# A change to a kernel

A Trainium2 kernel in Tile for eight cores. Each change is traced through the code before it is run; then its result is given, and at the end why.

## The inputs

From the reference program:

~~~python
D_MODEL = 1024
BATCH = 1
SEQ = 2048
DEPTH = 1
MIX_WIDTH = D_MODEL
HG_HEADS = 4
HG_DK = 128
HG_DV = 128
HG_KEY_WIDTH = HG_HEADS * HG_DK
HG_VAL_WIDTH = HG_HEADS * HG_DV
HG_CHUNK = 64
ATT_HEADS = 8
ATT_KV_HEADS = 2
ATT_GROUP = ATT_HEADS // ATT_KV_HEADS
ATT_HD = 64
ATT_Q_WIDTH = ATT_HEADS * ATT_HD
ATT_KV_WIDTH = ATT_KV_HEADS * ATT_HD
WINDOW = 128
ATT_BLOCK = 128
HG_COLS = 2 * HG_KEY_WIDTH + 2 * HG_VAL_WIDTH
ATT_COLS = ATT_Q_WIDTH + 2 * ATT_KV_WIDTH
IN_COLS = HG_COLS + ATT_COLS
D_FF = 2816
CONV_W = 3
EPS = 1e-6
kernel_name = "hymba_hgrn2_swa_sink_convffn"
_drawn_inputs = setup_float32
def setup_float32(seed: int = 0) -> dict:
    key = jax.random.key(0)
    ks = jax.random.split(key, 16)
    f32 = jnp.float32
    nrm = lambda k, shape, s: jax.random.normal(k, shape, f32) * s
    return {
        "x": jax.random.normal(ks[0], (BATCH, SEQ, D_MODEL), f32),
        "norm_mix_w": 1.0 + nrm(ks[1], (DEPTH, D_MODEL), 0.02),
        "w_in": nrm(ks[2], (DEPTH, D_MODEL, IN_COLS), D_MODEL ** -0.5),
        "b_attn": nrm(ks[3], (DEPTH, ATT_COLS), 0.02),
        "lb_logits": nrm(ks[4], (DEPTH + 1, HG_KEY_WIDTH), 0.1),
        "hg_norm_w": 1.0 + nrm(ks[5], (DEPTH, HG_DV), 0.02),
        "sinks": nrm(ks[6], (DEPTH, ATT_HEADS), 0.5),
        "w_out": nrm(ks[7], (DEPTH, MIX_WIDTH, D_MODEL), MIX_WIDTH ** -0.5),
        "norm_ffn_w": 1.0 + nrm(ks[8], (DEPTH, D_MODEL), 0.02),
        "w_gate": nrm(ks[9], (DEPTH, D_MODEL, D_FF), D_MODEL ** -0.5),
        "w_up": nrm(ks[10], (DEPTH, D_MODEL, D_FF), D_MODEL ** -0.5),
        "conv_w": nrm(ks[11], (DEPTH, CONV_W, D_FF), CONV_W ** -0.5),
        "conv_b": nrm(ks[12], (DEPTH, D_FF), 0.02),
        "w_down": nrm(ks[13], (DEPTH, D_FF, D_MODEL), D_FF ** -0.5),
        "final_norm_w": 1.0 + nrm(ks[14], (D_MODEL,), 0.02),
    }
def setup_float32(seed=0):
    import zlib
    import numpy as np
    out = dict(_drawn_inputs(seed))
    spreads = {}
    factors = {'norm_mix_w': 2.805,
     'b_attn': 12.252,
     'hg_norm_w': 5.616,
     'sinks': 64.0,
     'norm_ffn_w': 4.266,
     'conv_b': 5.941,
     'final_norm_w': 23.56}
    for name, (base, spread) in spreads.items():
        noise = np.random.default_rng([zlib.crc32(name.encode()), seed]).standard_normal(out[name].shape)
        drawn = base * np.exp(spread * noise) if base else spread * noise
        out[name] = __import__('jax').numpy.asarray(drawn.astype(out[name].dtype))
    for name, factor in factors.items():
        out[name] = (out[name] * factor).astype(out[name].dtype)
    return out
def setup_inputs():
    return {k: jnp.asarray(v).astype(jnp.bfloat16) for k, v in setup_float32(0).items()}
~~~

## The kernel

This version passes the check below. Parts that the changes do not touch are left out, as marked.

~~~python
import numpy as np
import concourse.bass as bass
import concourse.tile as tile
from concourse import mybir
from concourse.libnrt import PhysicalAddress, get_dma_mask_from_physical, logical_to_physical_core_id
from concourse.masks import make_identity
F32 = mybir.dt.float32
BF = mybir.dt.bfloat16
U16 = mybir.dt.uint16
AF = mybir.ActivationFunctionType
OP = mybir.AluOpType
AX = mybir.AxisListType
P = 128
D = 1024
KO = 8
FF = 2816
NFT = 22
EPS = 1e-6
NEG = -1e30
GROUPS = [list(range(8))]
def input_shard_spec():
    return {"x": (None, ("core_a", "core_b", "hbm"), None)}
def kernel(tc, ins, outs):
    nc = tc.nc
    from contextlib import ExitStack
    with ExitStack() as es:
        es.enter_context(tc.manual_schedule())
        build(tc, nc, ins, outs, es)
def build(tc, nc, ins, outs, es):
# ... lines 30 to 32 left out
    V, S, G, T = nc.vector, nc.scalar, nc.gpsimd, nc.tensor
# ... lines 34 to 43 left out
    def mmt(name):
        return mm.tile([P, 512], F32, name=name, tag="mm")
    def trt(name):
        return tr.tile([P, 1024], BF, name=name, tag="tr")
# ... lines 48 to 53 left out
    def wdma(dst, src, eng=None, depth=2):
        d = (eng or nc.sync).dma_start(dst, src)
        if len(paced) >= depth:
            tc.add_manual_dep(d.ins, paced[-depth].name,
                              mybir.DependencyInfo(mybir.DependencyClass.Sync, mybir.DependencyReason.DATA),
                              reason="pace")
        paced.append(d.ins)
    def wtile(name, tag, k=KO, n=512):
        return wpool.tile([P, k, n], BF, name=name, tag=tag)
    R_LB, R_BA = 0, 8
    NA = 14
    zrow = const.tile([P, 512], BF, name="zrow")
    V.memset(zrow[:], 0.0)
    wm = mmt("warm")
    def warm(n):
        for _ in range(n):
            T.matmul(wm[:], lhsT=zrow[:, 0:P], rhs=zrow[:], start=True, stop=True)
    warm(9)
    parA = const.tile([32, P], BF, name="parA")
    ba = ins["b_attn"][0]
    parN = const.tile([8, P], BF, name="parN")
# ... lines 75 to 77 left out
    for t in range(2):
        xt = keep.tile([P, D], BF, name=f"xt{t}")
# ... lines 80 to 89 left out
    ident = const.tile([P, P], BF, name="ident")
    make_identity(nc, ident[:])
    epsb = const.tile([P, 1], F32, name="epsb")
    V.memset(epsb[:], EPS)
    tab = np.zeros((8, 24), np.float32)
    for c in range(8):
        tab[c, :8] = (np.arange(8) < c).astype(np.float32)
        tab[c, 8] = 1.0 if c > 0 else 0.0
        tab[c, 9] = 0.0 if c > 0 else NEG
        tab[c, 16:24] = np.where(np.arange(8) < c, 0.0, NEG)
    tabd = nc.inline_tensor(tab, name="coretab")
    seg = const.tile([P, 2, 256], BF, name="seg")
    seg8 = const.tile([P, 4, 8], F32, name="seg8")
    cmask = const.tile([P, 512], BF, name="cmask")
    G.memset(cmask[:], 1.0)
    mP = const.tile([P, 2, P], BF, name="mP")
# ... lines 106 to 110 left out
    ct = const.tile([P, 24], F32, name="ct")
    G.dma_start(ct[:], tabd[bass.ds(pid, 1), :].broadcast_to([P, 24]))
    R_NF, R_CW, R_CB, R_HN = 0, 8, 74, 96
    NB = 97
    bvb = const.tile([P, P], BF, name="bvb")
    G.dma_start(bvb[:], ba[640:768].unsqueeze(0).broadcast_to([P, P]))
    sink = const.tile([P, 8], BF, name="sink")
    G.dma_start(sink[:], ins["sinks"][:, :].broadcast_to([P, 8]))
    parB = const.tile([P, P], BF, name="parB")
# ... lines 120 to 124 left out
    for t in range(2):
        sc = act.tile([P, 512], BF, name=f"sc{t}")
        G.memset(sc[:], 0.0)
        scs.append(sc)
    allst = act.tile([P, 8, 520], U16, name="allst")
    allkv = act.tile([P, 8, 256], BF, name="allkv")
    va = act.tile([P, 3, 2, 65], BF, name="va")
    V.memset(va[:, :, :, 64:65], 1.0)
    colls = ExitStack()
    cc1 = colls.enter_context(tc.collective(replica_groups=GROUPS, shared_outs=[allst[:], allkv[:]], sems=2))
    w_kv = wtile("w_kv", "h", KO, 256)
    wdma(w_kv[:], w_in[:, :, 2560:2816])
    w_aqn = wtile("w_aqn", "s9")
    wdma(w_aqn[:], w_in[:, :, 2048:2560])
    w_aq = wpool.tile([P, KO, 4, 2, 64], BF, name="w_aq", tag="s3")
# ... lines 140 to 151 left out
    def fchunk(lst, src, name, c, tag):
        n = min(512, FF - c * 512)
        t_ = wtile(f"{name}{c}", tag, KO, n)
        lst.append(t_)
        for a in range(2):
            wdma(t_[:, a * 4:a * 4 + 4, :], src[:, a * 4:a * 4 + 4, c * 512:c * 512 + n])
# ... lines 158 to 160 left out
    def rsqrt(dst, ssum, n, tag):
        ln = small.tile([P, dst.shape[1]], F32, name=f"ln_{tag}")
        S.activation(ln[:], ssum, AF.Ln, scale=1.0 / n, bias=epsb[:])
        S.activation(dst, ln[:], AF.Exp, scale=-0.5)
    uT = act.tile([P, KO, 256], BF, name="uT")
    invx, xns, xps = {}, {}, {}
    CA = 576
    def xstat(i):
        sa = small.tile([P, 1], F32, name=f"ssa{i}")
        sb = small.tile([P, 1], F32, name=f"ssb{i}")
        ja = rot.tile([P, D], BF, name="junk", tag="e", bufs=3)
        S.activation(ja[:, 0:CA], xtiles[i][:, 0:CA], AF.Square, accum_out=sa[:])
        jb = rot.tile([P, D], BF, name="junk", tag="pts", bufs=2)
        V.tensor_tensor_reduce(jb[:, CA:D], xtiles[i][:, CA:D], xtiles[i][:, CA:D], 1.0, 0.0, OP.mult, OP.add, sb[:])
        V.tensor_scalar(sb[:], sb[:], 1.0 / D, EPS, OP.mult, OP.add)
        invx[i] = small.tile([P, 1], F32, name=f"invx{i}")
        ln = small.tile([P, 1], F32, name=f"ln_x{i}")
        S.activation(ln[:], sa[:], AF.Ln, scale=1.0 / D, bias=sb[:])
        S.activation(invx[i][:], ln[:], AF.Exp, scale=-0.5)
    def xscale(i):
        xn = rot.tile([P, D], BF, name="xn", tag="xn")
        for a in range(2):
            V.tensor_scalar(xn[:, a * 512:a * 512 + 512], xtiles[i][:, a * 512:a * 512 + 512], invx[i][:], None, OP.mult)
        xns[i] = xn
    XP = {0: [(0, 2, "tr", "V"), (2, 2, "tr", "A"), (4, 2, "o_ps0", "V"), (6, 2, "o_ps1", "A")],
          1: [(0, 4, "tr", "V"), (4, 4, "tr", "A")]}
    def xtrans(i):
        for k0, n, tag, _ in XP[i]:
            tp = (tr if tag == "tr" else acc).tile([P, 1024], BF, name="xtp", tag=tag)
            for k in range(k0, k0 + n):
                T.transpose(tp[:, (k - k0) * P:(k - k0 + 1) * P], xns[i][:, k * P:(k + 1) * P], ident[:])
            xps[i, k0] = tp
    def xevac(i):
        for k0, n, _, E in XP[i]:
            if E == "A":
                for k in range(n):
                    S.activation(uT[:, k0 + k, i * P:(i + 1) * P], xps[i, k0][:, k * P:(k + 1) * P], AF.Copy,
                                 scale=pN[:, k0 + k:k0 + k + 1])
            else:
                V.tensor_tensor(uT[:, k0:k0 + n, i * P:(i + 1) * P], xps[i, k0][:, 0:n * P].rearrange("p (k t) -> p k t", k=n),
                                pN[:, k0:k0 + n].unsqueeze(2).broadcast_to([P, n, P]), OP.mult)
    pN_ps = mm.tile([P, 1024], BF, name="pN_ps", tag="mm")
    T.transpose(pN_ps[:, 0:8], parN[:], ident[0:8, 0:8])
    pN = const.tile([P, 8], F32, name="pN")
# ... lines 205 to 213 left out
    lbd = small.tile([P, 4], F32, name="lbd")
    bk8 = small.tile([P, 1], F32, name="bk8")
    pB = const.tile([P, P], F32, name="pB")
    hnw = const.tile([P, 1], F32, name="hnw")
    lbt = small.tile([P, 4], F32, name="lbt")
    cs = small.tile([P, 4], F32, name="cs")
    ncs = small.tile([P, 4], F32, name="ncs")
    omc = small.tile([P, 4], F32, name="omc")
    nsink = small.tile([P, 8], BF, name="nsink")
    def constants():
        V.tensor_tensor(lbd[:], pA[:, R_LB:R_LB + 4], pA[:, R_LB + 4:R_LB + 8], OP.subtract)
        V.tensor_scalar(bk8[:], pA[:, R_BA + 4:R_BA + 5], 0.125, None, OP.mult)
        S.activation(lbt[:], lbd[:], AF.Tanh, scale=0.5)
        V.tensor_scalar(cs[:], lbt[:], -0.25, 0.25, OP.mult, OP.add)
        V.tensor_scalar(cs[:], cs[:], 0.5 - 1.4e-5, None, OP.min)
        V.tensor_scalar(ncs[:], cs[:], -1.0, None, OP.mult)
        V.tensor_scalar(omc[:], cs[:], -1.0, 1.0, OP.mult, OP.add)
    uo = slice(0, 256)
    def projT(dst, wt, c0):
        for k in range(KO):
            T.matmul(dst, lhsT=wt[:, k, c0:c0 + P], rhs=uT[:, k, uo], start=(k == 0), stop=(k == KO - 1))
    def projN(ps, wt, c0, n, tok, stop=True):
        for k in range(KO):
            T.matmul(ps, lhsT=uT[:, k, tok], rhs=wt[:, k, c0:c0 + n], start=(k == 0), stop=(stop and k == KO - 1))
    def flat(t_):
        return t_.rearrange("p h t -> p (h t)")
    th = act.tile([P, 4, 256], F32, name="th")
    lf = act.tile([P, 4, 256], F32, name="lf")
    kk = act.tile([P, 4, 256], BF, name="kk")
    bc = lf
    bcf = flat(bc[:])
    vh = act.tile([P, 2, 512], BF, name="vh")
    qh = act.tile([P, 4, 256], BF, name="qh")
    kT = act.tile([P, 384], BF, name="kT")
    qT = act.tile([P, 4, 256], BF, name="qT")
    gs = act.tile([P, 2, 512], BF, name="gs")
    mixT = act.tile([P, KO, 256], BF, name="mixT")
    kend = act.tile([P, 4, 256], BF, name="kend")
    pay = act.tile([P, 520], U16, name="pay")
    Q16 = act.tile([P, 4, 256], BF, name="Q16")
    K16 = act.tile([P, 4, 256], BF, name="K16")
    K32 = act.tile([P, 4, 256], BF, name="K32")
    qe = act.tile([P, 4, 256], BF, name="qe")
    fps = {}
    def f_proj(g, t):
        if t == 0:
            fps[g] = mmt("f_ps")
        for a in range(2):
            for hh in range(2):
                for k in range(a * 4, a * 4 + 4):
                    T.matmul(fps[g][:, hh * 256 + t * P:hh * 256 + (t + 1) * P],
                             lhsT=w_f[:, k, (g * 2 + hh) * P:(g * 2 + hh + 1) * P], rhs=uT[:, k, t * P:(t + 1) * P],
                             start=(hh == 0 and k == 0), stop=(k == KO - 1), skip_group_check=True)
    f_proj(0, 0)
    xtrans(1)
    pA_ps = mm.tile([P, 1024], BF, name="pA_ps", tag="mm")
    T.transpose(pA_ps[:, 0:NA], parA[0:NA, :], ident[0:NA, 0:NA])
    pA = const.tile([P, 16], F32, name="pA")
# ... lines 272 to 278 left out
    def f_tanh(g):
        S.activation(th[:, g * 2:g * 2 + 2, :], fps[g][:].rearrange("p (h t) -> p h t", h=2), AF.Tanh, scale=0.5)
    def d_k(h, E):
        EN[E].tensor_scalar(kk[:, h, :], th[:, h, :], ncs[:, h:h + 1], cs[:, h:h + 1], OP.mult, OP.add)
    def d_ln(h):
        S.activation(lf[:, h, :], th[:, h, :], AF.Ln, scale=cs[:, h:h + 1], bias=omc[:, h:h + 1])
    def scan(g):
        V.tensor_tensor_scan(flat(bc[:, g * 2:g * 2 + 2, :]), flat(seg[:]), flat(lf[:, g * 2:g * 2 + 2, :]), 0.0,
                             OP.mult, OP.add)
    tk = {}
    EN = {"V": V, "P": G}
    def copy(E, dst, src):
        if E == "A":
            S.copy(dst, src)
        else:
            EN[E].tensor_copy(dst, src)
    def tsl(t):
        return slice(t * P, (t + 1) * P)
    def v_proj(t):
        tk["v", t] = mmt("v_ps")
        projN(tk["v", t][:], w_i, 0, 512, tsl(t))
    def v_ev(t, E):
        copy(E, vh[:, t, :], tk["v", t][:])
    def q_proj(g):
        ps = tk["q", g] = mmt("q_ps")
        for hh in range(2):
            projT(ps[:, hh * 256:hh * 256 + 256], w_q, (g * 2 + hh) * P)
    def q_ev(g, E):
        dst, src = qh[:, g * 2:g * 2 + 2, :], tk["q", g][:].rearrange("p (h t) -> p h t", h=2)
        if E == "A":
            S.activation(dst, src, AF.Copy, scale=128.0 ** -0.5)
        else:
            V.tensor_scalar(dst, src, 128.0 ** -0.5, None, OP.mult)
    def g_proj(t):
        tk["g", t] = mmt("g_ps")
        projN(tk["g", t][:], w_g, 0, 512, tsl(t))
    def g_act(t):
        tk["gt", t] = rot.tile([P, 512], BF, name="gt", tag="gt")
        S.activation(tk["gt", t][:], tk["g", t][:], AF.Tanh, scale=0.5)
    def g_mul(t):
        V.scalar_tensor_tensor(gs[:, t, :], tk["gt", t][:], 1.0, tk["g", t][:], OP.add, OP.mult)
    scx = act.tile([P, 512], BF, name="scx")
    kvp = scx[:, 0:256].rearrange("p (a b) -> p a b", a=2)
    def k_proj():
        ps = tk["k"] = mmt("k_ps")
        projT(ps[:, 0:256], w_kv, 0)
    def k_ev(E):
        if E == "A":
            S.activation(kT[:, P:384], tk["k"][:, 0:256], AF.Identity, scale=0.125, bias=bk8[:])
            return
        V.tensor_scalar(kT[:, P:384], tk["k"][:, 0:256], 0.125, bk8[:], OP.mult, OP.add)
    def va_proj():
        ps = tk["va"] = mmt("va_ps")
        for i in range(2):
            projN(ps[:, i * P:(i + 1) * P], w_kv, P, P, tsl(i))
    def va_ev():
        V.tensor_tensor(va[:, 1:3, :, 0:64], tk["va"][:, 0:256].rearrange("p (i c d) -> p i c d", i=2, c=2),
                        bvb[:].rearrange("p (c d) -> p c d", c=2).unsqueeze(1).broadcast_to([P, 2, 2, 64]), OP.add)
    def k_cp():
        G.tensor_copy(kvp[:, 0, :], kT[:, 256:384])
    def va_cp():
        G.tensor_copy(kvp[:, 1, :].rearrange("p (c d) -> p c d", c=2), va[:, 2, :, 0:64])
    def kv_send():
        inc = cc1.remote_dma_broadcast_einops(allkv[:], scx[:, 0:256], remote_sem=cc1.sems[0],
                                              repeat="R p f -> S p R f")
        cc1.wait_inc(cc1.sems[0], inc, acquire=[allkv[:]])
    def k_sel():
        G.tensor_copy(kT[:, 0:P].unsqueeze(1), allkv[:, bass.ds(prev, 1), 0:P])
    def va_sel():
        G.tensor_copy(va[:, 0:1, :, 0:64], allkv[:, bass.ds(prev, 1), P:256].rearrange("p r (c d) -> p r c d", c=2))
    def aq_cp(j, E):
        copy(E, w_aq[:, :, j], w_aqn[:].rearrange("p k (c j d) -> p k j c d", c=2, j=4)[:, :, j])
    def aq_proj(g):
        ps = tk["aq", g] = mmt("aq_ps")
        for hh in range(2):
            for k in range(KO):
                T.matmul(ps[:, hh * 256:hh * 256 + 256], lhsT=w_aq[:, k, g * 2 + hh].rearrange("p c d -> p (c d)"),
                         rhs=uT[:, k, uo], start=(k == 0), stop=(k == KO - 1))
    def aq_ev(g, E):
        if E == "A":
            for hh in range(2):
                j = g * 2 + hh
                S.activation(qT[:, j, :], tk["aq", g][:, hh * 256:hh * 256 + 256], AF.Identity, bias=pA[:, R_BA + j:R_BA + j + 1])
            return
        V.tensor_tensor(qT[:, g * 2:g * 2 + 2, :], tk["aq", g][:].rearrange("p (j t) -> p j t", j=2),
                        pA[:, R_BA + g * 2:R_BA + g * 2 + 2].unsqueeze(2).broadcast_to([P, 2, 256]), OP.add)
    def nsink_():
        V.tensor_scalar(nsink[:], sink[:], -1.0, None, OP.mult)
    def pb_t():
        tk["pB"] = trt("pB_ps")
        T.transpose(tk["pB"][:, 0:NB], parB[0:NB, :], ident[0:NB, 0:NB])
    def pb_ev():
        V.tensor_copy(pB[:, 0:NB], tk["pB"][:, 0:NB])
        V.tensor_scalar(hnw[:], pB[:, R_HN:R_HN + 1], 0.5, None, OP.mult)
    def ke_exp(g):
        ek = tk["ek", g] = rot.tile([P, 2, 256], BF, name="ek", tag="gt")
        for hh in range(2):
            h = g * 2 + hh
            S.activation(ek[:, hh, :], bc[:, h, :], AF.Exp, scale=-1.0, bias=bc[:, h, 255:256])
    def ke_mul(g, E):
        EN[E].tensor_tensor(kend[:, g * 2:g * 2 + 2, :], tk["ek", g][:], kk[:, g * 2:g * 2 + 2, :], OP.mult)
    def ke_T():
        ktp = tk["ktp"] = trt("ktp")
        for h in range(4):
            for t in range(2):
                T.transpose(ktp[:, (h * 2 + t) * P:(h * 2 + t + 1) * P], kend[:, h, t * P:(t + 1) * P], ident[:])
    def ke_ev(E):
        kendT = tk["kendT"] = rot.tile([P, 1024], BF, name="kendT", tag="pts")
        copy(E, kendT[:], tk["ktp"][:])
    def state():
        st_ps = tk["st"] = mmt("st_ps")
        for h in range(4):
            for t in range(2):
                T.matmul(st_ps[:, h * P:(h + 1) * P], lhsT=tk["kendT"][:, (h * 2 + t) * P:(h * 2 + t + 1) * P],
                         rhs=vh[:, t, h * P:(h + 1) * P], start=(t == 0), stop=(t == 1))
    def st_ev(E):
        copy(E, pay[:, 0:512].bitcast(BF), tk["st"][:])
    def pay_l():
        V.tensor_copy(pay[:, 512:520].bitcast(F32), bc[:, :, 255])
    def st_send():
        inc = cc1.remote_dma_broadcast_einops(allst[:], pay[:], remote_sem=cc1.sems[1], repeat="R p f -> S p R f")
        cc1.wait_inc(cc1.sems[1], inc, acquire=[allst[:]])
        colls.close()
    def blk(ap, B):
        return ap.rearrange("p (n b) -> p n b", b=B)
    def ldiff(B, E):
        bv_ = blk(bcf, B)
        d = tk["d", B] = rot.tile([P, 1024], F32, name="d", tag="d", bufs=3)
        EN[E].tensor_tensor(blk(d[:], B), bv_, bv_[:, :, B // 2 - 1:B // 2].broadcast_to([P, 1024 // B, B]), OP.subtract)
    def lexp(B):
        e = tk["e", B] = rot.tile([P, 1024], BF, name="e", tag="e", bufs=3)
        ev, dv, hB = blk(e[:], B), blk(tk["d", B][:], B), B // 2
        S.activation(ev[:, :, 0:hB], dv[:, :, 0:hB], AF.Exp, scale=-1.0)
        S.activation(ev[:, :, hB:B], dv[:, :, hB:B], AF.Exp)
    ms = {B: act.tile([P, 4, 256], BF, name=f"m{B}") for B in (64, 128, 256)}
    def lmul(B, E):
        mv, ev, hB = blk(flat(ms[B][:]), B), blk(tk["e", B][:], B), B // 2
        EN[E].tensor_tensor(mv[:, :, 0:hB], ev[:, :, 0:hB], blk(flat(kk[:]), B)[:, :, 0:hB], OP.mult)
        EN[E].tensor_tensor(mv[:, :, hB:B], ev[:, :, hB:B], blk(flat(qh[:]), B)[:, :, hB:B], OP.mult)
    K32v = blk(flat(K32[:]), 32)
    def d16_(E):
        b16 = blk(bcf, 16)
        d16 = tk["d16"] = rot.tile([P, 1024], F32, name="d16", tag="d", bufs=3)
        EN[E].tensor_tensor(blk(d16[:], 16), b16, b16[:, :, 7:8].broadcast_to([P, 64, 16]), OP.subtract)
    def d32_(E):
        b32 = blk(bcf, 32)
        dB = tk["d32"] = rot.tile([P, 32, 16], F32, name="dB", tag="d", bufs=3)
        EN[E].tensor_tensor(dB[:], b32[:, :, 0:16], b32[:, :, 23:24].broadcast_to([P, 32, 16]), OP.subtract)
    def lq_e():
        e = tk["eq"] = rot.tile([P, 1024], BF, name="eq", tag="e", bufs=3)
        S.activation(e[:], tk["d16"][:], AF.Exp)
    def lq_m(E):
        EN[E].tensor_tensor(flat(Q16[:]), tk["eq"][:], flat(qh[:]), OP.mult)
    def lk_e():
        e = tk["ek16"] = rot.tile([P, 1024], BF, name="ek16", tag="e", bufs=3)
        S.activation(e[:], tk["d16"][:], AF.Exp, scale=-1.0)
    def lk_m(E):
        EN[E].tensor_tensor(flat(K16[:]), tk["ek16"][:], flat(kk[:]), OP.mult)
    def l32_e():
        e = tk["eB"] = rot.tile([P, 32, 16], BF, name="eB", tag="e", bufs=3)
        S.activation(e[:], tk["d32"][:], AF.Exp, scale=-1.0)
    def l32_m(E):
        EN[E].tensor_tensor(K32v[:, :, 0:16], tk["eB"][:], blk(flat(kk[:]), 32)[:, :, 0:16], OP.mult)
        EN[E].tensor_copy(K32v[:, :, 16:32], blk(flat(K16[:]), 32)[:, :, 16:32])
    def fs_e():
        e = tk["eqe"] = rot.tile([P, 1024], BF, name="eqe", tag="e", bufs=3)
        S.activation(e[:], bcf, AF.Exp)
    def fs_m(E):
        EN[E].tensor_tensor(flat(qe[:]), tk["eqe"][:], flat(qh[:]), OP.mult)
    sinkv = sink[:].rearrange("p (c j) -> p c j", c=2)
    nsinkv = nsink[:].rearrange("p (c j) -> p c j", c=2)
    ons = [act.tile([P, 8, 64], BF, name=f"on{t}") for t in range(2)]
    negc = const.tile([P, P], BF, name="negc")
    pmask = const.tile([P, 512], BF, name="pmask")
    def mb0_():
        G.memset(negc[:], 0.0)
        G.tensor_scalar(negc[:], negc[:], ct[:, 9:10], None, OP.add)
        G.tensor_scalar(pmask[:], cmask[:], -1.0, 1.0, OP.mult, OP.add)
    def a_scores(t, g):
        tk["mx", t, g] = small.tile([P, 2, 2], F32, name=f"mx{t}{g}")
# ... lines 459 to 471 left out
    def a_merge(t, g, c):
        ps = tk["s", t, g, c]
        V.copy_predicated(ps[:, 256:512], mP[:].rearrange("p h k -> p (h k)").bitcast(U16), ps[:, 0:256])
    def a_max(t, g, c):
        V.tensor_reduce(tk["mx", t, g][:, c, :], tk["s", t, g, c][:, 256:512].rearrange("p (h k) -> p h k", h=2), AX.X, OP.max)
    def a_nm(t, g):
        nm = tk["nm", t, g] = small.tile([P, 2, 2], F32, name=f"nm{t}{g}")
        V.scalar_tensor_tensor(nm[:], tk["mx", t, g][:], -1.0, nsinkv[:, :, g * 2:g * 2 + 2], OP.mult, OP.min)
        es_ = tk["es", t, g] = small.tile([P, 2, 2], F32, name=f"es{t}{g}")
        V.tensor_tensor(es_[:], nm[:], sinkv[:, :, g * 2:g * 2 + 2], OP.add)
    def a_exp(t, g, c):
        if c == 0:
            tk["pe", t, g] = rot.tile([P, 2, 2, P], BF, name="pe", tag="pe")
        for jj in range(2):
            S.activation(tk["pe", t, g][:, c, jj, :], tk["s", t, g, c][:, 256 + jj * P:256 + (jj + 1) * P], AF.Exp,
                         bias=tk["nm", t, g][:, c, jj:jj + 1])
    def a_es(t, g):
        S.activation(tk["es", t, g][:], tk["es", t, g][:], AF.Exp)
    def a_T(t, g):
        pe_ = tk["pe", t, g]
        ptp = tk["ptp", t, g] = trt("ptp")
        for c in range(2):
            for jj in range(2):
                i = c * 2 + jj
                T.transpose(ptp[:, i * P:(i + 1) * P], pe_[:, c, jj, :], ident[:])
    def a_ev(t, g, E):
        tk["pl", t, g] = rot.tile([P, 512], BF, name="pl", tag="pl")
        copy(E, tk["pl", t, g][:], tk["ptp", t, g][:, 0:512])
    def a_mask(t, g, kind, E):
        if ("pts", t, g) not in tk:
            tk["pts", t, g] = rot.tile([P, 1024], BF, name="pts", tag="pts")
        dst, src = tk["pts", t, g][:, kind * 512:kind * 512 + 512], tk["pl", t, g][:]
        EN[E].tensor_tensor(dst, src, (pmask, cmask)[kind][:], OP.mult)
    def a_pv(t, g):
        pts = tk["pts", t, g]
        po = tk["po", t, g] = acc.tile([P, 2, 2, 65], F32, name="po", tag=f"o_ps{g}")
        for c in range(2):
            for jj in range(2):
                for kb in range(2):
                    i = kb * 4 + c * 2 + jj
                    T.matmul(po[:, c, jj, :], lhsT=pts[:, i * P:(i + 1) * P], rhs=va[:, t + kb, c, :], start=(kb == 0),
                             stop=(kb == 1), skip_group_check=True)
    def a_on(t, g):
        po = tk["po", t, g]
        sm = small.tile([P, 2, 2, 1], F32, name=f"sm{t}{g}")
        V.tensor_tensor(sm[:], po[:, :, :, 64:65], tk["es", t, g][:].unsqueeze(3), OP.add)
        V.reciprocal(sm[:], sm[:])
        V.tensor_tensor(ons[t][:].rearrange("p (c j) d -> p c j d", c=2)[:, :, g * 2:g * 2 + 2, :], po[:, :, :, 0:64],
                        sm[:].broadcast_to([P, 2, 2, 64]), OP.mult)
    def a_fin(t):
        tp = tk["fin", t] = trt("otp")
        onf = ons[t][:].rearrange("p h d -> p (h d)")
        for k in range(4):
            T.transpose(tp[:, k * P:(k + 1) * P], onf[:, k * P:(k + 1) * P], ident[:])
    def a_fev(t, E):
        copy(E, mixT[:, 4:8, t * P:(t + 1) * P], tk["fin", t][:, 0:512].rearrange("p (j t) -> p j t", j=4))
# ... lines 528 to 550 left out
    def h_ev(t):
        V.copy_predicated(scs[t][:], cmask[:].bitcast(U16), tk["hs", t][:])
    def x_scores():
        x_ps = tk["xs"] = mmt("x_ps")
        m256 = ms[256]
        for h in range(4):
            T.matmul(x_ps[:, h * P:(h + 1) * P], lhsT=m256[:, h, 0:P], rhs=m256[:, h, P:256], start=True, stop=True)
    def x_ev(E):
        copy(E, scx[:], tk["xs"][:])
    W = small.tile([P, 4, 8], F32, name="W")
    Lp = small.tile([P, 4, 8], F32, name="Lp")
    Lt = small.tile([P, 4, 8], F32, name="Lt")
    def w_suf():
        V.tensor_tensor(Lp[:], allst[:, :, 512:520].bitcast(F32).rearrange("p r h -> p h r"),
                        ct[:, 0:8].unsqueeze(1).broadcast_to([P, 4, 8]), OP.mult)
        V.tensor_tensor_scan(flat(Lp[:]), flat(seg8[:]), flat(Lp[:]), 0.0, OP.mult, OP.add)
        V.tensor_tensor(Lt[:], Lp[:, :, 7:8].broadcast_to([P, 4, 8]), Lp[:], OP.subtract)
        V.tensor_tensor(Lt[:], Lt[:], ct[:, 16:24].unsqueeze(1).broadcast_to([P, 4, 8]), OP.add)
    def w_exp():
        S.activation(W[:], Lt[:], AF.Exp)
    Sst = allst[:, :, 0:512].bitcast(BF).rearrange("p r (h v) -> p r h v", h=4)
    def sc(j, E):
        if E != "A":
            EN[E].tensor_tensor(Sst[:, j], Sst[:, j], W[:, :, j:j + 1].broadcast_to([P, 4, P]), OP.mult)
            return
        for h in range(4):
            S.activation(Sst[:, j, h], Sst[:, j, h], AF.Copy, scale=W[:, h, j:j + 1])
    si_order = []
    Sin = act.tile([P, 512], BF, name="Sin")
    o_ps = {}
    def state_in(j):
        if "si" not in tk:
            tk["si"] = tr.tile([P, 512], F32, name="si_ps", tag="tr")
        si_order.append(j)
        T.matmul(tk["si"][:], lhsT=ident[:], rhs=allst[:, j, 0:512].bitcast(BF), start=(len(si_order) == 1),
                 stop=(len(si_order) == 7), skip_group_check=True)
    def sin_ev(E):
        copy(E, Sin[:], tk["si"][:])
    def intra(t):
        ps = acc.tile([P, 512], F32, name=f"o_ps{t}", tag=f"o_ps{t}")
        for h in range(4):
            T.matmul(ps[:, h * P:(h + 1) * P], lhsT=scs[t][:, h * P:(h + 1) * P], rhs=vh[:, t, h * P:(h + 1) * P],
                     start=(h == 0), stop=False, skip_group_check=True)
        if t == 1:
            for h in range(4):
                T.matmul(ps[:, h * P:(h + 1) * P], lhsT=scx[:, h * P:(h + 1) * P], rhs=vh[:, 0, h * P:(h + 1) * P],
                         start=False, stop=False, skip_group_check=True)
        o_ps[t] = ps
    def inter(t):
        for h in range(4):
            T.matmul(o_ps[t][:, h * P:(h + 1) * P], lhsT=qe[:, h, t * P:(t + 1) * P], rhs=Sin[:, h * P:(h + 1) * P],
                     start=False, stop=(h == 3), skip_group_check=True)
    def o_sq(t):
        tk["sso", t] = small.tile([P, 4], F32, name=f"sso{t}")
        for h in range(4):
            junk = rot.tile([P, D], BF, name="junk", tag="junkTrue", bufs=1)
            S.activation(junk[:, 0:P], o_ps[t][:, h * P:(h + 1) * P], AF.Square, accum_out=tk["sso", t][:, h:h + 1])
    def o_rs(t):
        tk["invo", t] = small.tile([P, 4], F32, name=f"invo{t}")
        rsqrt(tk["invo", t][:], tk["sso", t][:], 128, f"o{t}")
    def o_g(t):
        og = tk["og", t] = rot.tile([P, 512], BF, name="og", tag="gt")
        for h in range(4):
            V.scalar_tensor_tensor(og[:, h * P:(h + 1) * P], o_ps[t][:, h * P:(h + 1) * P], tk["invo", t][:, h:h + 1],
                                   gs[:, t, h * P:(h + 1) * P], OP.mult, OP.mult)
    def o_T(t):
        otp = tk["otp", t] = trt("otp")
        for h in range(4):
            T.transpose(otp[:, h * P:(h + 1) * P], tk["og", t][:, h * P:(h + 1) * P], ident[:])
    def o_ev(t, E):
        dst, src = mixT[:, 0:4, t * P:(t + 1) * P], tk["otp", t][:, 0:512].rearrange("p (h t) -> p h t", h=4)
        if E == "A":
            S.activation(dst, src, AF.Copy, scale=hnw[:])
        else:
            V.tensor_scalar(dst, src, hnw[:], None, OP.mult)
    h_ps = {}
    def outproj(t, n, ks, first, last):
        if first:
            h_ps[t, n] = mmt("h_ps")
        for k in ks:
            T.matmul(h_ps[t, n][:], lhsT=mixT[:, k, t * P:(t + 1) * P], rhs=wo[k // 4][:, k % 4, n * 512:n * 512 + 512],
                     start=(first and k == ks[0]), stop=(last and k == ks[-1]))
    hres = keep.tile([P, 2, D], F32, name="hres")
    vT = keep.tile([P, KO, 258], BF, name="vT")
    AT, HG = (4, 5, 6, 7), (0, 1, 2, 3)
    def res(t, n):
        V.tensor_tensor(hres[:, t, n * 512:n * 512 + 512], h_ps[t, n][:], xtiles[t + 1][:, n * 512:n * 512 + 512], OP.add)
    def h_sq(t, n):
        if n == 0:
            tk["ss2", t] = small.tile([P, 2], F32, name=f"ss2{t}")
        junk = rot.tile([P, D], BF, name="junk", tag="junkTrue", bufs=1)
        S.activation(junk[:, 0:512], hres[:, t, n * 512:n * 512 + 512], AF.Square, accum_out=tk["ss2", t][:, n:n + 1])
    def h_sum(t):
        tk["ssh", t] = small.tile([P, 1], F32, name=f"ssh{t}")
        V.tensor_tensor(tk["ssh", t][:], tk["ss2", t][:, 0:1], tk["ss2", t][:, 1:2], OP.add)
    def h_rs(t):
        tk["invh", t] = small.tile([P, 1], F32, name=f"invh{t}")
        rsqrt(tk["invh", t][:], tk["ssh", t][:], D, f"h{t}")
    def vn(t, a, E):
        if ("vn", t) not in tk:
            tk["vn", t] = rot.tile([P, D], BF, name="vn", tag="xn")
        dst, src = tk["vn", t][:, a * 512:a * 512 + 512], hres[:, t, a * 512:a * 512 + 512]
        if E == "A":
            S.activation(dst, src, AF.Copy, scale=tk["invh", t][:])
        else:
            EN[E].tensor_scalar(dst, src, tk["invh", t][:], None, OP.mult)
    def h_T(t, a):
        tp = tk["vtp", t, a] = trt("vtp")
        for k in range(4):
            T.transpose(tp[:, k * P:(k + 1) * P], tk["vn", t][:, (a * 4 + k) * P:(a * 4 + k + 1) * P], ident[:])
    def vt_ev(t, a, E):
        src = tk["vtp", t, a]
        if E == "A":
            for k in range(4):
                S.activation(vT[:, a * 4 + k, 2 + t * P:2 + (t + 1) * P], src[:, k * P:(k + 1) * P], AF.Copy,
                             scale=pB[:, R_NF + a * 4 + k:R_NF + a * 4 + k + 1])
            return
        V.tensor_tensor(vT[:, a * 4:a * 4 + 4, 2 + t * P:2 + (t + 1) * P], src[:, 0:512].rearrange("p (k t) -> p k t", k=4),
                        pB[:, R_NF + a * 4:R_NF + a * 4 + 4].unsqueeze(2).broadcast_to([P, 4, P]), OP.mult)
    AHEAD = 8
    up_ps = {}
    def up_half(ft, t):
        wt = wu[ft // 4]
        c0 = (ft % 4) * P
        if t == 0 and ft % 2 == 0:
            up_ps[ft // 2] = mmt("up_ps")
        o = (ft % 2) * 256 + t * P
        for k in range(KO):
            T.matmul(up_ps[ft // 2][:, o:o + P], lhsT=wt[:, k, c0:c0 + P], rhs=vT[:, k, 2 + t * P:2 + (t + 1) * P],
                     start=(k == 0), stop=(k == KO - 1), skip_group_check=True)
    def table(name):
        S.preload_act_table_set(name)
    TL, TE, TS = "natural_log_exp_and_others", "exp_and_others", "silu_and_others"
# ... lines 684 to 799 left out
        "pT01": lambda: a_T(0, 1),
        "ss1": lambda: sc(1, 'A'),
        "ss4": lambda: sc(4, 'P'),
        "si0": lambda: state_in(0),
        "gs0": lambda: g_mul(0),
        "si2": lambda: state_in(2),
        "he1": lambda: h_ev(1),
        "s10": lambda: a_scores(1, 0),
        "ss3": lambda: sc(3, 'P'),
        "pe01": lambda: a_ev(0, 1, 'A'),
        "si1": lambda: state_in(1),
        "mg100": lambda: a_merge(1, 0, 0),
        "si5": lambda: state_in(5),
        "tNL2": lambda: table(TL),
        "mg101": lambda: a_merge(1, 0, 1),
        "si4": lambda: state_in(4),
        "mk010": lambda: a_mask(0, 1, 0, 'P'),
        "mx100": lambda: a_max(1, 0, 0),
        "si6": lambda: state_in(6),
        "si3": lambda: state_in(3),
        "mx101": lambda: a_max(1, 0, 1),
        "in0": lambda: intra(0),
        "sine": lambda: sin_ev('A'),
        "nm10": lambda: a_nm(1, 0),
        "s11": lambda: a_scores(1, 1),
        "mk011": lambda: a_mask(0, 1, 1, 'V'),
        "ex100": lambda: a_exp(1, 0, 0),
        "mg110": lambda: a_merge(1, 1, 0),
        "pv01": lambda: a_pv(0, 1),
        "mg111": lambda: a_merge(1, 1, 1),
        "it0": lambda: inter(0),
        "ex101": lambda: a_exp(1, 0, 1),
        "on01": lambda: a_on(0, 1),
        "osq0": lambda: o_sq(0),
        "pT10": lambda: a_T(1, 0),
        "mx110": lambda: a_max(1, 1, 0),
        "fin0": lambda: a_fin(0),
        "mx111": lambda: a_max(1, 1, 1),
        "in1": lambda: intra(1),
        "ors0": lambda: o_rs(0),
        "nm11": lambda: a_nm(1, 1),
        "it1": lambda: inter(1),
        "fev0": lambda: a_fev(0, 'V'),
        "ex110": lambda: a_exp(1, 1, 0),
        "pe10": lambda: a_ev(1, 0, 'V'),
        "at01": lambda: outproj(0, 1, AT, True, False),
        "og0": lambda: o_g(0),
        "ex111": lambda: a_exp(1, 1, 1),
        "osq1": lambda: o_sq(1),
        "pT11": lambda: a_T(1, 1),
        "mk100": lambda: a_mask(1, 0, 0, 'V'),
        "mk101": lambda: a_mask(1, 0, 1, 'P'),
        "oT0": lambda: o_T(0),
        "pe11": lambda: a_ev(1, 1, 'V'),
        "at00": lambda: outproj(0, 0, AT, True, False),
        "oe0": lambda: o_ev(0, 'V'),
        "ors1": lambda: o_rs(1),
        "mk110": lambda: a_mask(1, 1, 0, 'V'),
        "mk111": lambda: a_mask(1, 1, 1, 'P'),
        "es11": lambda: a_es(1, 1),
        "es10": lambda: a_es(1, 0),
        "og1": lambda: o_g(1),
        "pv10": lambda: a_pv(1, 0),
        "hg00": lambda: outproj(0, 0, HG, False, True),
        "on10": lambda: a_on(1, 0),
        "pv11": lambda: a_pv(1, 1),
        "hg01": lambda: outproj(0, 1, HG, False, True),
        "on11": lambda: a_on(1, 1),
        "rs00": lambda: res(0, 0),
        "fin1": lambda: a_fin(1),
        "oT1": lambda: o_T(1),
        "fev1": lambda: a_fev(1, 'V'),
        "hq00": lambda: h_sq(0, 0),
        "rs01": lambda: res(0, 1),
        "at10": lambda: outproj(1, 0, AT, True, False),
        "oe1": lambda: o_ev(1, 'A'),
        "hq01": lambda: h_sq(0, 1),
        "at11": lambda: outproj(1, 1, AT, True, False),
        "hsu0": lambda: h_sum(0),
        "hrs0": lambda: h_rs(0),
        "hg10": lambda: outproj(1, 0, HG, False, True),
        "vna0": lambda: vn(0, 0, 'A'),
        "vnb0": lambda: vn(0, 1, 'V'),
        "hT01": lambda: h_T(0, 1),
        "rs10": lambda: res(1, 0),
        "hT00": lambda: h_T(0, 0),
        "vtb0": lambda: vt_ev(0, 1, 'A'),
        "hg11": lambda: outproj(1, 1, HG, False, True),
        "vta0": lambda: vt_ev(0, 0, 'V'),
        "hq10": lambda: h_sq(1, 0),
        "u0": lambda: up_half(0, 0),
        "rs11": lambda: res(1, 1),
        "u1": lambda: up_half(1, 0),
        "hq11": lambda: h_sq(1, 1),
        "u6": lambda: up_half(6, 0),
        "u2": lambda: up_half(2, 0),
        "hsu1": lambda: h_sum(1),
        "hrs1": lambda: h_rs(1),
        "u3": lambda: up_half(3, 0),
        "tSI": lambda: table(TS),
        "vna1": lambda: vn(1, 0, 'V'),
        "u7": lambda: up_half(7, 0),
        "vnb1": lambda: vn(1, 1, 'V'),
        "hT10": lambda: h_T(1, 0),
        "hT11": lambda: h_T(1, 1),
        "vta1": lambda: vt_ev(1, 0, 'A'),
        "u4": lambda: up_half(4, 0),
        "vtb1": lambda: vt_ev(1, 1, 'V'),
        "u5": lambda: up_half(5, 0),
    }
    order = """
    f10 f11 mb0 f01 th1 kk2 k th0 kk3 tNL1 kk1 kk0 va aqc1 aqc3 aqc0 nsk aq0 ln1 vaev aqc2 kev ln0 ln2 kcp sc0 vcp
    ln3 kvs v0 tEX sc1 d256 d16 ke1 v1 ke0 payl aqe0 vev0 kend0 d32 lke kend1 ktp vev1 e256 q1 kte lkm lqe d64
    vsel ksel st qe1 d128 s00 ste q0 fse sts mg000 mg001 mx001 mx000 pbt nm00 aq1 qe0 pbe ex000 m256 fsm ex001 lqm
    l3e xs e128 aqe1 pT00 l3m s01 pe00 m128 g1 e64 mk000 mk001 mg011 xe mg010 m64 mx011 es00 mx010 pv00 gt1 g0
    nm01 wsuf es01 ex010 gs1 wexp ex011 ss5 ss6 ss2 hs0 on00 ss0 hs1 gt0 he0 pT01 ss1 ss4 si0 gs0 si2 he1 s10 ss3
    pe01 si1 mg100 si5 tNL2 mg101 si4 mk010 mx100 si6 si3 mx101 in0 sine nm10 s11 mk011 ex100 mg110 pv01 mg111 it0
    ex101 on01 osq0 pT10 mx110 fin0 mx111 in1 ors0 nm11 it1 fev0 ex110 pe10 at01 og0 ex111 osq1 pT11 mk100 mk101
    oT0 pe11 at00 oe0 ors1 mk110 mk111 es11 es10 og1 pv10 hg00 on10 pv11 hg01 on11 rs00 fin1 oT1 fev1 hq00 rs01
    at10 oe1 hq01 at11 hsu0 hrs0 hg10 vna0 vnb0 hT01 rs10 hT00 vtb0 hg11 vta0 hq10 u0 rs11 u1 hq11 u6 u2 hsu1 hrs1
    u3 tSI vna1 u7 vnb1 hT10 hT11 vta1 u4 vtb1 u5
    """.split()
    for s in order:
        print('OPID', s, nc.next_id())
        stages[s]()
    print('OPID', 'END', nc.next_id())
    hsend = keep.tile([P, 16], BF, name="hsend")
    V.tensor_copy(hsend[:].rearrange("p (k c) -> p k c", c=2), vT[:, :, 256:258])
    hall = keep.tile([P, 8, 16], BF, name="hall")
    with tc.collective(replica_groups=GROUPS, shared_outs=[hall[:]], sems=1) as cc:
        inc = cc.remote_dma_broadcast_einops(hall[:], hsend[:], remote_sem=cc.sems[0], repeat="R p f -> S p R f")
        cc.wait_inc(cc.sems[0], inc, acquire=[hall[:]])
    fchunk(wg_, w_gate, "g", 1, "s0")
    fchunk(wu, w_up, "u", 2, "s1")
    fchunk(wg_, w_gate, "g", 2, "s2")
    fchunk(wu, w_up, "u", 3, "s3")
    fchunk(wg_, w_gate, "g", 3, "s4")
    fchunk(wu, w_up, "u", 5, "h")
    fchunk(wu, w_up, "u", 4, "s6")
    wu[4], wu[5] = wu[5], wu[4]
    fchunk(wg_, w_gate, "g", 4, "s5")
    mixes.close()
    act = es.enter_context(tc.sbuf_pool(name="late", bufs=1, reuse_waits="tile"))
    rot = es.enter_context(tc.sbuf_pool(name="lrot", bufs=2, reuse_waits="tile"))
    upT = act.tile([P, NFT, 256], BF, name="upT")
    aT = act.tile([P, NFT, 256], BF, name="aT")
    fnw = act.tile([P, D], BF, name="fnw")
    wd = []
    def up(ft):
        wt = wu[ft // 4]
        c0 = (ft % 4) * P
        ps = mmt("up_ps")
        for k in range(KO):
            T.matmul(ps[:, 0:256], lhsT=wt[:, k, c0:c0 + P], rhs=vT[:, k, 2:258], start=(k == 0), stop=(k == KO - 1))
        S.copy(upT[:, ft, :], ps[:, 0:256])
    def gate(ft):
        wt = wg_[ft // 4]
        c0 = (ft % 4) * P
        ps = mmt("gate_ps")
        for k in range(KO):
            T.matmul(ps[:, 0:258], lhsT=wt[:, k, c0:c0 + P], rhs=vT[:, k, :], start=(k == 0), stop=(k == KO - 1))
        y = rot.tile([P, 256], F32, name="y", tag="y")
        S.activation(y[:], ps[:, 0:256], AF.Identity, scale=pB[:, R_CW + ft:R_CW + ft + 1],
                     bias=pB[:, R_CB + ft:R_CB + ft + 1])
        y2 = rot.tile([P, 256], F32, name="y2", tag="y2")
        V.scalar_tensor_tensor(y2[:], ps[:, 1:257], pB[:, R_CW + 22 + ft:R_CW + 23 + ft], y[:], OP.mult, OP.add)
        y3 = rot.tile([P, 256], F32, name="y3", tag="y3")
        V.scalar_tensor_tensor(y3[:], ps[:, 2:258], pB[:, R_CW + 44 + ft:R_CW + 45 + ft], y2[:], OP.mult, OP.add)
        return y3
    def gate_fin(ft, y3):
        sg = rot.tile([P, 256], BF, name="sg", tag="sg")
        S.activation(sg[:], y3[:], AF.Silu)
        G.tensor_tensor(aT[:, ft, :], sg[:], upT[:, ft, :], OP.mult)
    def dchunk(c, tag):
        n = 4 if c < 5 else 2
        t_ = wtile(f"d{c}", tag, n, D)
        wdma(t_[:], w_down[:, c * 4:c * 4 + n, :])
        wd.append(t_)
    for ft in range(AHEAD):
        up_half(ft, 1)
        if ft % 2:
            S.copy(upT[:, ft - 1:ft + 1, :], up_ps[ft // 2][:].rearrange("p (f t) -> p f t", f=2))
        if ft == 3:
            fchunk(wg_, w_gate, "g", 5, "s7")
    V.tensor_scalar(vT[:, :, 0:2].unsqueeze(1), hall[:, bass.ds(prev, 1), :].rearrange("p r (k c) -> p r k c", c=2),
                    ct[:, 8:9], None, OP.mult)
    nc.sync.dma_start(fnw[:], ins["final_norm_w"][:].unsqueeze(0).broadcast_to([P, D]))
    frees = {0: [(0, "s9")], 4: [(1, "s8")], 8: [(2, "s0"), (3, "s1")], 12: [(4, "s2")], 16: [(5, "s3")]}
    pend = []
    for ft in range(NFT):
        for c, tag in frees.get(ft, ()):
            dchunk(c, tag)
        pend.append((ft, gate(ft)))
        if ft + AHEAD < NFT:
            up(ft + AHEAD)
        if len(pend) > 1:
            gate_fin(*pend.pop(0))
    gate_fin(*pend.pop(0))
    S.preload_act_table_set("natural_log_exp_and_others")
    outv = out[0].rearrange("(r t p) n -> t p r n", t=2, p=P)
    pieces = [(0, 0, 1024), (1, 0, 256), (1, 256, 512), (1, 512, 768), (1, 768, 1024)]
    rvs = [act.tile([P, 8, b - a], BF, name=f"rv{pi}") for pi, (t, a, b) in enumerate(pieces)]
    fins = [act.tile([P, D], BF, name=f"fin{t}") for t in range(2)]
    with tc.collective(replica_groups=GROUPS, shared_outs=[rv[:] for rv in rvs], sems=len(pieces) + 2) as cc:
        for t in range(2):
            chunks = [(0, 512), (512, 1024)] if t == 0 else [(0, 512), (512, 896), (896, 1024)]
            mine = [(pi, a, b) for pi, (pt, a, b) in enumerate(pieces) if pt == t]
            ss2 = small.tile([P, 3], F32, name=f"ssf2{t}")
            for ci, (a, b) in enumerate(chunks):
                ps = mmt("d_ps")
                for k in range(NFT):
                    T.matmul(ps[:, 0:b - a], lhsT=aT[:, k, t * P:(t + 1) * P], rhs=wd[k // 4][:, k % 4, a:b],
                             start=(k == 0), stop=(k == NFT - 1))
                V.tensor_tensor(hres[:, t, a:b], ps[:, 0:b - a], hres[:, t, a:b], OP.add)
                junk = rot.tile([P, 512], BF, name="junk", tag="junk", bufs=1)
                S.activation(junk[:, 0:b - a], hres[:, t, a:b], AF.Square, accum_out=ss2[:, ci:ci + 1])
                if ci == len(chunks) - 2:
                    ssum = small.tile([P, 1], F32, name=f"ssf{t}")
                    V.tensor_reduce(ssum[:], ss2[:, 0:ci + 1], AX.X, OP.add)
                    V.tensor_scalar(ssum[:], ssum[:], 1.0 / D, EPS, OP.mult, OP.add)
                    continue
                if ci == len(chunks) - 1:
                    a = chunks[ci - 1][0]
                V.tensor_tensor(hres[:, t, a:b], hres[:, t, a:b], fnw[:, a:b], OP.mult)
            invf = small.tile([P, 1], F32, name=f"invf{t}")
            lnf = small.tile([P, 1], F32, name=f"lnf{t}")
            S.activation(lnf[:], ss2[:, len(chunks) - 1:len(chunks)], AF.Ln, scale=1.0 / D, bias=ssum[:])
            S.activation(invf[:], lnf[:], AF.Exp, scale=-0.5)
            for i, (pi, a, b) in enumerate(mine):
                if i % 2:
                    S.activation(fins[t][:, a:b], hres[:, t, a:b], AF.Copy, scale=invf[:])
                else:
                    V.tensor_scalar(fins[t][:, a:b], hres[:, t, a:b], invf[:], None, OP.mult)
            for arm in tc.SwitchCoreId([mybir.EngineType.Pool], n=256):
                rank = arm.logical % 8
                dst = logical_to_physical_core_id(arm.logical - rank, arm.node_id_4, trn_type="TRN2")
                free = get_dma_mask_from_physical(arm.pa.phys, dst)
                engines = [e for e in range(16) if free >> e & 1][-8:]
                pa = PhysicalAddress.from_phys(dst)
                for pi, a, b in mine:
                    n = b - a if rank else 16
                    cc.remote_dma(rvs[pi][:, rank, 0:n], fins[t][:, a:a + n], remote_sem=cc.sems[pi],
                                  local_sem=cc.sems[len(pieces) + t], pid=pa.pnc, routing_id=pa.rid,
                                  dma_engine_mask=sum(1 << e for e in engines))
        for t in range(2):
            n = sum(pt == t for pt, _, _ in pieces)
            cc.wait_inc(cc.sems[len(pieces) + t], 8 * n, acquire_for_writing=[fins[t][:]])
        with tc.If(pid == 0):
            nc.sync.dma_start(outv[0][:, 0, :], fins[0][:])
            for pi, (t, a, b) in enumerate(pieces):
                if pi == 1:
                    nc.sync.dma_start(outv[1][:, 0, :], fins[1][:])
                cc.wait_inc(cc.sems[pi], 64, acquire=[rvs[pi][:]])
                nc.sync.dma_start(outv[t][:, 1:8, a:b], rvs[pi][:, 1:8, :])
~~~

## The check

Each version is built for the chip and then run in the instruction-level simulator with its race detector on. The run must end, and the outputs must be finite and agree with the reference within bounds. A version can fail by a data race, a semaphore race, a deadlock, NaN or inf, wrong values, a read of memory that it has not written, or a refusal by the build. The simulator fills memory that was never written with NaN and refuses most reads of bytes that still belong to an earlier tile. Tile gives a tile its slot at its first write; tiles of one tag take their slots in the order in which the code first writes them, while other ready work may be reordered; a deadlock over slots is found when the kernel is built. The race detector takes semaphore waits and drains, with what follows from them, as order. Queue order serves between TensorE's matmuls and transposes, except in the row-tile case below; on another engine it does not order a compute instruction's write after an earlier compute instruction's read, whatever the distance. It also counts as data races, when nothing orders them, two engines on one PSUM bank and 32-partition quadrant, reads included; two matmuls from different row tiles of one tiling mode into one bank and quadrant; and two Pool instructions in which different Q7 cores both read or both write the same 16 partitions, the cores being counted from each operand's start partition. A wait on an engine's compute instruction covers its earlier compute instructions. Most reads of SBUF or PSUM bytes last written under another tensor's name are refused, padding included.

## Change 1, to the kernel above

~~~diff
--- before.py
+++ after.py
@@ -997,10 +997,10 @@
     gate_fin(*pend.pop(0))
     S.preload_act_table_set("natural_log_exp_and_others")
     outv = out[0].rearrange("(r t p) n -> t p r n", t=2, p=P)
-    pieces = [(0, 0, 1024), (1, 0, 256), (1, 256, 512), (1, 512, 768), (1, 768, 1024)]
+    pieces = [(0, 0, 512), (0, 512, 1024), (1, 0, 256), (1, 256, 512), (1, 512, 768), (1, 768, 1024)]
     rvs = [act.tile([P, 8, b - a], BF, name=f"rv{pi}") for pi, (t, a, b) in enumerate(pieces)]
     fins = [act.tile([P, D], BF, name=f"fin{t}") for t in range(2)]
-    with tc.collective(replica_groups=GROUPS, shared_outs=[rv[:] for rv in rvs], sems=len(pieces) + 2) as cc:
+    with tc.collective(replica_groups=GROUPS, shared_outs=[rv[:] for rv in rvs], sems=len(pieces) + 3) as cc:
         for t in range(2):
             chunks = [(0, 512), (512, 1024)] if t == 0 else [(0, 512), (512, 896), (896, 1024)]
             mine = [(pi, a, b) for pi, (pt, a, b) in enumerate(pieces) if pt == t]
@@ -1038,7 +1038,7 @@
                 pa = PhysicalAddress.from_phys(dst)
                 for pi, a, b in mine:
                     n = b - a if rank else 16
-                    cc.remote_dma(rvs[pi][:, rank, 0:n], fins[t][:, a:a + n], remote_sem=cc.sems[pi],
+                    cc.remote_dma(rvs[pi][:, rank, 0:n], fins[t][:, a:a + n], remote_sem=cc.sems[pi] if rank else cc.sems[len(pieces) + 2],
                                   local_sem=cc.sems[len(pieces) + t], pid=pa.pnc, routing_id=pa.rid,
                                   dma_engine_mask=sum(1 << e for e in engines))
         for t in range(2):
@@ -1047,7 +1047,7 @@
         with tc.If(pid == 0):
             nc.sync.dma_start(outv[0][:, 0, :], fins[0][:])
             for pi, (t, a, b) in enumerate(pieces):
-                if pi == 1:
+                if pi == 2:
                     nc.sync.dma_start(outv[1][:, 0, :], fins[1][:])
-                cc.wait_inc(cc.sems[pi], 64, acquire=[rvs[pi][:]])
+                cc.wait_inc(cc.sems[pi], 56, acquire=[rvs[pi][:]])
                 nc.sync.dma_start(outv[t][:, 1:8, a:b], rvs[pi][:, 1:8, :])
~~~

### Trace

1. Hunks in order.
   - `pieces` grows from 5 to 6: piece 0, (0,0,1024), becomes (0,0,512) and (0,512,1024). `rvs` therefore has six tiles, and the t=1 pieces move to indices 2..5.
   - `sems` goes from 5+2=7 to 6+3=9.
   - `remote_sem` becomes `cc.sems[pi] if rank else cc.sems[len(pieces) + 2]`, so rank 0 signals index 8.
   - `pi == 1` becomes `pi == 2`.
   - The wait falls from 64 to 56.

2. Space and shapes. Per partition the old `rv0` is 8·1024·2 = 16384 bytes, and the two new tiles are 8·512·2 = 8192 each. The sum is unchanged. The tiles have distinct names `rv0`..`rv5`, so they share no tag. No space growth arises here.

3. Does `fins[0]` still get every column? For t=0, `mine` = [(0,0,512),(1,512,1024)]. At i=0, `V.tensor_scalar(fins[t][:, a:b], ...)` writes 0:512; at i=1, `S.activation(fins[t][:, a:b], ...)` writes 512:1024. Both read SBUF `hres` and `invf`, legal operands for those engines. `hres[:,0]` is final by then: at ci=0 the `continue` is taken, and at ci=1 `a = chunks[ci - 1][0]` sets a=0, so V multiplies 0:1024 by `fnw`. The S read follows a V write of a Tile-tracked tile, which takes a dependency. For t=1 the pieces alternate V, S, V, S as before.

4. Remote writes. For rank r≠0, n=512 or 256 and `rvs[pi][:, rank, 0:n]` takes `fins[t][:, a:a + n]`, within both tiles. Rank 0 sends n=16 columns to row 0. The store `outv[t][:, 1:8, a:b], rvs[pi][:, 1:8, :]` reads rows 1..7 only, all written in full by ranks 1..7. Row 0 columns 16 onward are unwritten but unread. Row 0 of the output comes from `fins`.

5. Do 56 counts cover all seven senders? The mask holds the last eight free engines, and the old wait of 64 over eight senders is 8 each. With rank 0 moved away, 7·8 = 56 lands on `cc.sems[pi]`, and 56 needs all seven complete. Only ranks 1..7 increment that index, so no foreign increment can fill it. The receive waits close.

6. Local semaphores: index 6 for t=0 and 7 for t=1. For t=0, n=2 gives 16, matching two sends of 8; for t=1, n=4 gives 32, matching four. Index 8 does not collide with 6 or 7, and 9 semaphores are allocated.

7. Order of stores. At pi=0 and 1 the t=0 stores go out; at pi=2, `outv[1][:, 0, :]` is stored from `fins[1]`, before piece 2, the first t=1 piece. Destinations are disjoint: columns 0:512 and 512:1024 of rows 1..7, then the t=1 quarters. Sound.

8. Who waits on index 8? On core 0 it receives six self-sends of 8, a total of 48. The printed waits inside this collective are `cc.sems[len(pieces) + t]` for t=0,1, indices 6 and 7, and `cc.sems[pi]` for 0..5. Index 8 has no `wait_inc`. In the old code, these increments were among the 64 that core 0 awaited.

9. Can the local wait stand in? `local_sem` reaches 16 and 32 on rank 0, with `acquire_for_writing=[fins[t][:]]`, which names the source as free again. The remote semaphore is a separate increment. The Trainium skill's DMA page says that only a semaphore's full count shows landing, and that engines finish independently; it does not state that a remote increment precedes the local one. So the 48 increments on index 8, and the row 0 writes they announce, have no printed wait ordering them before the collective ends and its semaphores are given back or cleared.

10. Does the unwaited row 0 write also meet a data access? `acquire=[rvs[pi][:]]` names the whole tile, row 0 included, after 56 counts that no longer include the self-send. The actual store skips row 0, so no byte read overlaps. Whether the acquire itself counts as access is not shown.

11. Weighing. Values, counts, space and reads come out right. The exposed place is semaphore 8: incremented 48 times on core 0, awaited nowhere, in a collective whose other semaphores are all awaited where they are incremented. An end-of-collective or end-of-kernel clear would be unordered with those increments, which would be a semaphore race. How the collective retires its semaphores is not printed, so a pass remains possible if the local completion is taken as ordering the remote increment. The forecast is a semaphore race on the unawaited index, ahead of a pass.

Verdict before the run: it fails with a semaphore race (chance of passing: 36 in 100).

### Result

The version failed with a semaphore race.

~~~text
concourse.bass_interp.WorkerRaceCondition: Worker process crashed during simulation: 1 (exit code 1)
Worker 1 raised bass_rust.SemaphoreRace: Pool (I-5876) clears semaphore 103:collective_2_88 from 64 to 0 but is not ordered after these increments of it, which may then land after it:
core 0 (I-2220) (incremented it to 24)
core 0 (I-2221) (incremented it to 32)
core 0 (I-2833) (incremented it to 40)
core 0 (I-2834) (incremented it to 48)
core 0 (I-2835) (incremented it to 56)
core 0 (I-2836) (incremented it to 64)
~~~

## Trying a fix

Steps 8 and 9 found it. Semaphore 103 is index 8: core 0's six self-sends, two for t=0 (I-2220, I-2221) and four for t=1 (I-2833 to I-2836), add the last 48 of 64 before Pool's clear, I-5876. A declared 48 is missing.

~~~diff
--- before.py
+++ after.py
@@ -1052,2 +1052,3 @@
                 cc.wait_inc(cc.sems[pi], 56, acquire=[rvs[pi][:]])
                 nc.sync.dma_start(outv[t][:, 1:8, a:b], rvs[pi][:, 1:8, :])
+            cc.wait_inc(cc.sems[len(pieces) + 2], 48, acquire=[rv[:] for rv in rvs])
~~~

The declaration covers 6 · 8 = 48 increments on core 0, the only receiver, so the end of the kernel waits for them before the clear. It follows the loop, so no store waits for a self-send. Space is unchanged. The risks are a second acquire of the same tiles, and the earlier 16 on semaphore 103. The existing waits in the same arm make a pass likely. Chance of passing: 80 in 100.

The patched version passed the check.

The run confirms that declaring 48 on index 8 closes the race, and that the whole-tile `acquire` lists pass; the patched version was not run on a chip. The source of the first 16 on semaphore 103 was not traced. The patch cures the fault: the self-sends are now waited for before the clear. It sits after the last store, so it gives up no part of the change. No other printed slot lacks its count.

## Why change 1 failed

The deciding rule, settled from the tools, is that every announced count is waited for at the end of the kernel. An unannounced one is not, so if the kernel awaits it nowhere else either, nothing puts the clear of the slot after its increments. Before the change, rank 0's self-sends were among the 64 that `cc.wait_inc(cc.sems[pi], 64, ...)` announced on each piece's slot.

On a chip this would likely do no harm, and only the checker objects.

The trace in hindsight. Step 8 decided it, and it holds. The result settles the doubt in steps 9 and 11: the local completions on indices 6 and 7 do not order the remote increments before the clear. How the slot is retired was a guess in step 9 and is now shown as a Pool clear. The trace did not foresee the starting 16, which takes the cleared value to 64. On the question in step 10, the patched version keeps the acquire of row 0 after 56 counts and passes, so the check does not object to it there.

To carry over. When a change moves some senders to a new `remote_sem` slot, check that the receiving core announces that slot's full count with a `wait_inc`, since lowering the old slot's count removes the wait that covered them.
